# A change to a kernel

A Trainium2 kernel in raw Bass. Each change is traced through the code before it is run; then its result is given, and at the end why.

## The inputs

From the reference program:

~~~python
D_MODEL = 1024
BATCH = 1
SEQ = 512
DEPTH = 1
ATTN_WIDTH = D_MODEL // 2
ATTN_HEAD_DIM = 64
ATTN_QK_DIM = ATTN_HEAD_DIM // 2
ATTN_HEADS = ATTN_WIDTH // ATTN_HEAD_DIM
POOL_WIDTH = D_MODEL // 4
POOL_WINDOWS = (2, 4, 8, 16)
POOL_GROUPS = len(POOL_WINDOWS)
POOL_GROUP_DIM = POOL_WIDTH // POOL_GROUPS
CONV_WIDTH = D_MODEL // 4
CONV_GROUPS = 4
CONV_K = 3
MIX_WIDTH = ATTN_WIDTH + POOL_WIDTH + CONV_WIDTH
IN_WIDTH = 3 * ATTN_WIDTH + POOL_WIDTH + 3 * CONV_WIDTH
D_FF = ((8 * D_MODEL // 3 + 255) // 256) * 256
Q_BLOCK = 128
EPS = 1e-6
HEAD_DIM = 64
NA_HEADS = 8
NB_HEADS = 8
NB_KV_HEADS = 2
GRID_W = 64
NA_KH_MAX = 8
NA_KW = 16
WIN = 128
BLOCK = 128
ROPE_THETA = 10000.0
D_FF_2 = 2816
WIDTH_A = NA_HEADS * HEAD_DIM
WIDTH_BQ = NB_HEADS * HEAD_DIM
WIDTH_BKV = NB_KV_HEADS * HEAD_DIM
D_IN = 3 * WIDTH_A + WIDTH_BQ + 2 * WIDTH_BKV + 2 * D_MODEL
_drawn_inputs = setup_inputs
def setup_inputs(seed=0):
    out = dict(first_inputs(seed))
    for name, value in second_inputs(seed + 1).items():
        if name != "x":
            out[name + "_2"] = value
    return out
def setup_inputs(seed=0):
    import zlib
    import numpy as np
    out = dict(_drawn_inputs(seed))
    spreads = {}
    factors = {'lambda_q1': 8.0,
     'lambda_k1': 8.0,
     'lambda_q2': 5.505,
     'lambda_k2': 8.0,
     'ffn1_norm_2': 6.576,
     'mix_norm_2': 8.0,
     'na_rpb_2': 8.0,
     'sink_logit_2': 8.0,
     'ffn2_norm_2': 19.583,
     'final_norm_2': 7.539}
    for name, (base, spread) in spreads.items():
        noise = np.random.default_rng([zlib.crc32(name.encode()), seed]).standard_normal(out[name].shape)
        drawn = base * np.exp(spread * noise) if base else spread * noise
        out[name] = __import__('jax').numpy.asarray(drawn.astype(out[name].dtype))
    for name, factor in factors.items():
        out[name] = (out[name] * factor).astype(out[name].dtype)
    return out
~~~

## The kernel

This version passes the check below. Parts that the changes do not touch are left out, as marked.

~~~python
from contextlib import ExitStack, contextmanager
import concourse.bass as bass
import numpy as np
from concourse import mybir
P = 128
T = 512
D = 1024
KD = D // P
TT = T // P
FF = 2816
KF = FF // P
HALF = KF // 2
H = 8
DQ1 = 32
DH = 64
GRID = 64
NEAR_ROWS, NEAR_COLS = 8, 16
DR = 2 * NEAR_ROWS - 1
DC = 2 * NEAR_COLS - 1
WIN = 128
EPS = 1e-6
# ... lines 22 to 37 left out
SH1, SC1, GT1, SH2, SC2, GT2 = (KD * j for j in range(6))
N_MOD = 6 * KD
# ... lines 40 to 72 left out
def repeat(eng, times, slopes):
    before = [(c, c.n, s) for c, s in slopes]
    with eng.Fori(0, times) as i:
        for c, _, s in before:
            c.i, c.slope = i, s
        yield i
    for c, n, s in before:
        assert c.n - n == s, (c.n - n, s)
        c.n, c.i = n + s * times, None
def program(nc, ins, out):
    ctx = ExitStack()
    with ctx:
        def sem(name):
            return ctx.enter_context(nc.semaphore(name))
        BASE = 16512
        END = nc.sbuf_usable_end
        area = {"at": BASE}
        def place(name, shape, dt=F32, at=None):
            size = int(np.prod(shape[1:])) * BYTES
            size += -size % 32
            where = area["at"] if at is None else at
            if at is None:
                area["at"] += size
                assert area["at"] <= END, (name, area["at"], END)
            return nc.alloc_sbuf_tensor_at(name, list(shape), dt, offset=where)
        def region(start, limit, items):
            at, got = start, []
            for name, shape, dt in items:
                size = int(np.prod(shape[1:])) * BYTES
                got.append(place(name, shape, dt, at))
                at += size + (-size % 32)
# ... lines 104 to 111 stand in the diff
        w_lo = place("w_lo", [P, 2, HALF * P], F32R)
        ident = place("ident", [P, P])
        turn_m = place("turn_m", [P, P])
        rows = place("rows", [P, P])
        vcol = place("vcol", [P, P])
        modc = place("modc", [P, N_MOD])
        scale1 = place("scale1", [P, KD])
        scale2 = place("scale2", [P, KD])
        gff = place("gff", [P, KD])
        cact = place("cact", [P, KD])
        small = place("small", [P, 32])
# ... lines 123 to 128 left out
        acc = place("acc", [P, 2, T])
        sq = place("sq", [P, 2, 2, T])
        rs = place("rs", [P, T])
        rs_half = place("rs_half", [P, T])
        rs_fin = place("rs_fin", [P, T])
        OVER = area["at"]
        BIG_SIZE = 2 * KF * T * BYTES
        BIG = END - BIG_SIZE
        BIG -= BIG % 32
# ... lines 138 to 153 stand in the diff
            ("v1_lo", [P, TT, T], F32R), ("wt_hi", [P, 2, TT, 2 * P], F32R),
            ("wt_lo", [P, 2, TT, 2 * P], F32R), ("o1", [P, 4, T], F32), ("p1", [P, 3, 2, T], F32),
            ("alibi", [P, 2, 2 * T - P], F32), ("dist", [P, 2 * T - P], F32)])
        y_side = place("y_side", [P, 4, T], F32, at1)
        assert at1 + 4 * T * BYTES <= BIG_END
        (pool_u, pool_s, pool_d, conv_c, conv_u, wpool_bd), _ = region(OVER, BIG, [
            ("pool_u", [P, T + 16], F32), ("pool_s", [P, 2, T + 16], F32), ("pool_d", [P, T], F32),
            ("conv_c", [P, 2, T], F32), ("conv_u", [P, 2, T + 2], F32), ("wpool_bd", [P, 2, P], F32)])
# ... lines 162 to 168 left out
        (qa, ka, va_hi, va_lo, qb, vb_hi, vb_lo, near, wt2_hi, wt2_lo, za, p2), _ = region(BIG2, END, [
            ("qa", [P, 4, T], F32), ("ka", [P, 4, T], F32), ("va_hi", [P, TT, T], F32R),
            ("va_lo", [P, TT, T], F32R), ("qb", [P, 4, T], F32), ("vb_hi", [P, TT, P], F32R),
            ("vb_lo", [P, TT, P], F32R), ("near", [P, 2, DR - 1, GRID], F32),
            ("wt2_hi", [P, 2, TT, 2 * P], F32R), ("wt2_lo", [P, 2, TT, 2 * P], F32R),
            ("za", [P, KD, T], F32), ("p2", [P, 3, T], F32)])
# ... lines 175 to 181 left out
        (t_sa, t_sb, t_m), _ = region(WT_AT + 2 * size4 + KD * T * BYTES, END, [
            (n, [P, T], F32) for n in ("t_sa", "t_sb", "t_m")])
        o_tok = place("o_tok", [P, TT, D], at=BIG)
        psum = ctx.enter_context(nc.psum_tensor("psum", [P, 8, T], F32))
        n_rpb = ins["rpb"].shape[0]
        rpb_rows = nc.dram_tensor("rpb_rows", (GRID, n_rpb), F32, kind="Internal").ap()
        S_V, S_Q0, S_MIX1 = 0, 4, 6
        S_OUT1 = 20
        S_GU = [28, 88, 198]
        S_DN = [72, 132, 242]
# ... lines 192 to 198 stand in the diff
            return HALF if any(a <= s < a + 2 * KD for a in S_DN) else KD
        def pieces_of(s):
# ... lines 201 to 207 stand in the diff
        rows_landed, x_landed, const_landed = sem("rows_landed"), sem("x_landed"), sem("const_landed")
        lam_landed, dist_landed, table_landed = sem("lam_landed"), sem("dist_landed"), sem("table_landed")
        rpb_copied = sem("rpb_copied")
# ... lines 211 to 217 stand in the diff
        lam_exp, lam_prod = sem("lam_exp"), sem("lam_prod")
        cact_set, x_rms, xn_set, mod_set, x_root = sem("cact_set"), sem("x_rms"), sem("xn_set"), sem("mod_set"), sem("x_root")
        h_high, h_ready = sem("h_high"), sem("h_ready")
        v_high = sem("v_high")
        alibi_set, expd, combined, wt_high = sem("alibi_set"), sem("expd"), sem("combined"), sem("wt_high")
        pads_set, pooled, conv_ready, conved, wpool_set = sem("pads_set"), sem("pooled"), sem("conv_ready"), sem("conved"), sem("wpool_set")
        side_set, o_squared, sub_scaled, y_set = sem("side_set"), sem("o_squared"), sem("sub_scaled"), sem("y_set")
        squared, summed, acc_clear = sem("squared"), sem("summed"), sem("acc_clear")
        cols_set, scale_set, root2 = sem("cols_set"), sem("scale_set"), sem("root2")
        scaled_x = sem("scaled_x")
        gate_scaled, gate_act, hid_set, hid_high, hid_ready = (sem(n) for n in (
            "gate_scaled", "gate_act", "hid_set", "hid_high", "hid_ready"))
        x_new = sem("x_new")
        roped, y2_high = sem("roped"), sem("y2_high")
# ... lines 232 to 240 left out
        bank, before, full, free_at = {}, {}, {}, {}
        last_turn, n_full, n_free = {}, [0] * 8, [0] * 8
        def plan(name, b, complete=None, read=None):
            if complete is None:
                n_full[b] += 1
                complete = (filled[b], n_full[b])
            if read is None:
                n_free[b] += 1
                read = (emptied[b], n_free[b])
            bank[name], before[name], full[name], free_at[name] = b, last_turn.get(b), complete, read
            last_turn[b] = name
        def plan_slab(name, b, s, read=None):
            plan(name, b, (w_used, s + 1), read)
        plan("vectors", 7)
        for k in range(KD):
# ... lines 256 to 264 stand in the diff
        plan_slab(("slab", S_Q0 + 1), 6, S_Q0 + 1)
        for u in range(UN1):
            for m in range(2):
# ... lines 268 to 279 stand in the diff
            plan(("sum", name), 6)
            if two:
                plan(("scale", name), 7)
                plan(("scale2", name), 6, read=(scale_set, nth))
            else:
                plan(("scale", name), 7, read=(scale_set, nth))
        def plan_ffn(f):
            for n in range(KF):
# ... lines 288 to 293 stand in the diff
        for n in range(KD):
            plan_slab(("out1", n), 4 + n % 2, S_OUT1 + n, (x_new, NEW_X["out1"] + n + 1))
        plan_scale("ffn0", 1)
# ... lines 297 to 327 left out
        def along(value, n, i=None, step=1):
# ... lines 329 to 332 left out
        N_CONSTS = 7
# ... lines 334 to 344 left out
        def wait_filled(eng, name, n=None, i=None, step=1):
            key = name if n is None else (*name, n)
            s_, v = full[key]
            if i is not None:
                v = along(lambda m: full[(*name, m)][1], n, i, step)
            eng.wait_ge(s_, v)
            return bank[key]
        def wait_emptied(eng, name):
            eng.wait_ge(*free_at[name])
        block = ctx.enter_context(nc.Block())
        @block.tensor
        def _(pe):
            def bank_of(name):
                return bank[name]
            def take(name, n=None, i=None, step=1):
                key = name if n is None else (*name, n)
                if i is not None:
                    key = (*name, n)
                    assert before[key] == (*name, n - step)
                    pe.wait_ge(free_at[key][0], along(lambda m: free_at[(*name, m)][1], n - step, i, step))
                elif before[key] is not None:
                    pe.wait_ge(*free_at[before[key]])
                return bank[key]
# ... lines 368 to 386 left out
            pe.transpose(psum[:, 7, 0:N_ROWS], rows[0:N_ROWS, :], ident[0:N_ROWS, 0:N_ROWS]).then_inc(filled[7], 1)
            pe.wait_ge(x_landed, 16 * TT)
            for src, name in ((x_tok, "x"), (xn_tok, "xn")):
                for k in range(KD):
                    if name == "xn" and k == 0:
                        pe.wait_ge(xn_set, TT)
                    b = take((name, k))
                    for i in range(TT):
# ... lines 395 to 421 stand in the diff
                    b = take(("v1", i)) if s == S_V else i
                    for j in range(2):
                        k = 2 * (s - S_V) + j
# ... lines 425 to 429 left out
                last.then_inc(w_used, 1)
            def whole(name, s, xs=hs, ready=None):
# ... lines 432 to 434 left out
                last.then_inc(w_used, 1)
# ... lines 436 to 446 left out
            for t in range(UN1 + 4):
# ... lines 448 to 461 left out
                if 0 <= u < UN1:
# ... lines 463 to 466 left out
                    last.then_inc(filled[b], 1)
                if t >= 5 and t % 2:
# ... lines 469 to 475 left out
                    b = take(("o1", g))
                    for kt in range(TT):
# ... lines 478 to 483 stand in the diff
                    for c2, src in enumerate((pool_d, pool_t)):
                        b = take(("pool", c2))
                        pe.matmul(psum[:, b, :], wpool_bd[:, c2, :], src[:, :], start=True, stop=True)\
                          .then_inc(filled[b], 1)
            b = take("sub_sum")
            pe.wait_ge(consts_set, N_CONSTS)
            for c in range(4):
                pe.wait_ge(o_squared, c + 1)
                for i in range(TT):
# ... lines 493 to 498 stand in the diff
                for i in range(TT):
                    for j in range(2):
                        at = 8 * i + 2 * c + j
                        last = pe.matmul(psum[DH * j:DH * j + DH, b, P * i:P * i + P],
                                         rsub[:, at:at + 1].to_broadcast([P, DH]), ident[:, :], start=True, stop=True)
                last.then_inc(filled[b], 1)
            ys = YS
            def out_proj(key, s0, xs, js, ready):
                def two(n0, i=None):
                    for n in (n0, n0 + 1):
                        await_slab(s0 + n, i, 2)
                        b = take((key,), n, i, 2)
                        chunk(psum[:, b, :], s0 + n, js, xs, ready).then_inc(w_used, 1)
# ... lines 512 to 532 left out
            def ffn(f, between):
                s0 = S_GU[f]
                h0 = 8 * GEN[f"ffn{f}"]
                def pair(n, i=None):
                    for key, sl in (("gate", 0), ("up", 1)):
                        await_slab(s0 + 2 * n + sl, i, 2)
                        b = take((key, f), n, i)
                        chunk(psum[:, b, :], s0 + sl, range(KD), hs, (h_ready, h0)).then_inc(w_used, 1)
                        if n == 0 and sl == 0:
                            between()
                def down_pair(n0, i=None):
                    for n in (n0, n0 + 1):
                        for half in range(2):
                            s = S_DN[f] + 2 * n + half
                            await_slab(s, i, 4)
                            b = take(("down", f), n, i, 2) if half == 0 else bank_of(("down", f, n))
                            ks = range(HALF * half, HALF * half + HALF)
                            chunk(psum[:, b, :], s, range(HALF), [(hid_hi[:, k, :], hid_lo[:, k, :]) for k in ks],
                                  (hid_ready, KF * f + HALF * half), half == 0, half == 1).then_inc(w_used, 1)
                pair(0)
# ... lines 553 to 558 stand in the diff
            ffn(0, lambda: None)
            def scale_ffn1():
                token_sums("ffn1", "down0", 2)
                spread(("scale", "ffn1"), 8, 2)
                spread(("scale2", "ffn1"), 4, 3)
# ... lines 564 to 670 left out
            for i in range(TT):
                for half in range(2):
# ... lines 673 to 677 left out
                    last.then_inc(filled[b], 1)
        @block.sync
        def _(sp):
# ... lines 681 to 699 stand in the diff
            def load(s, src, j0=0, j1=KD, n=P):
                sp.dma_start(raw(s, j0, j1, n), src).then_inc(raw_landed[s % 2], 16)
            w1 = ins["w_in"][0].rearrange("(k p) n -> p k n", p=P)
# ... lines 703 to 711 left out
            def columns(s0, w):
                src = w.rearrange("(k p) n -> p k n", p=P)
# ... lines 714 to 717 left out
            def ffn(f, w_gate, w_up, w_down):
                gate, up = (w.rearrange("(k p) n -> p k n", p=P) for w in (w_gate, w_up))
                with repeat(sp, KF, []) as i:
                    for n, src in enumerate((gate, up)):
                        free(S_GU[f] + n, i, 2)
                        load(S_GU[f] + n, src[:, :, bass.ds(i * P, P)])
                down = w_down.rearrange("(k p) n -> p k n", p=P)
                with repeat(sp, KD, []) as i:
                    for n in range(2):
                        free(S_DN[f] + n, i, 2)
                        load(S_DN[f] + n, down[:, HALF * n:HALF * n + HALF, bass.ds(i * P, P)], 0, HALF)
# ... lines 729 to 763 left out
            for i in range(TT):
                for side in tok_set:
                    sp.wait_ge(side, i + 1)
                sp.dma_start(out[0, P * i:P * i + P, :], o_tok[:, i, :]).then_inc(out_landed, 16)
            sp.wait_ge(out_landed, 16 * TT)
        @block.scalar
        def _(act):
            act.dma_start(ident[:, :], ins["k_ident"]).then_inc(const_landed, 16)
            act.dma_start(turn_m[:, :], ins["k_turn"]).then_inc(const_landed, 16)
            for name, n in VECTORS:
                r = ROW_OF[name]
                act.dma_start(rows[r:r + n, :], ins[name]).then_inc(rows_landed, 16)
            for n, name in enumerate(("lambda_q1", "lambda_q2", "lambda_k1", "lambda_k2")):
                act.dma_start(lamrow[:, DQ1 * n:DQ1 * n + DQ1], ins[name].to_broadcast([P, DQ1]))\
                   .then_inc(lam_landed, 16)
            act.dma_start(sink, ins["sink_logit_2"].to_broadcast([P, H])).then_inc(lam_landed, 16)
            act.dma_start(dist[:, :], ins["k_dist"]).then_inc(dist_landed, 16)
            for c in range(2):
                act.dma_start(count_sb[c], ins["k_count"][:, c, :]).then_inc(count_landed, 16)
            def split_high(s, i=None, step=1):
                act.wait_ge(raw_landed[s % 2], along(lambda m: landed_at[m], s, i, step))
                if s >= 2:
                    act.wait_ge(w_used, s - 1 if i is None else i * step + s - 1)
                n = tiles_of(s) * P
                act.activation(w_hi[:, s % 2, 0:n], w_raw[:, s % 2, 0:n], ACT.Identity).then_inc(w_high, 1)
            wait_emptied(act, "vectors")
            c0 = ROW_OF["c"]
            act.activation(cact[:, :], vcol[:, c0:c0 + KD], ACT.Silu).then_inc(cact_set, 1)
            act.wait_ge(x_landed, 16 * TT)
            for i in range(TT):
                if i:
                    act.wait_ge(x_rms, i)
                act.activation(junk[:, :], x_tok[:, i, :], ACT.Square, accum_out=rcol[:, i:i + 1]).then_inc(x_rms, 1)
            act.wait_ge(x_rms, TT)
            act.wait_ge(consts_set, N_CONSTS)
            act.activation(rcol[:, 4:8], rcol[:, 0:4], ACT.Sqrt, bias=eps, scale=1.0 / D).then_inc(x_root, 1)
            act.wait_ge(lam_prod, 1)
            act.activation(lamrow[:, 194:196], lamrow[:, 192:194], ACT.Exp).then_inc(lam_exp, 1)
# ... lines 802 to 813 stand in the diff
                               scale=scale1[:, k:k + 1]).then_inc(h_high, 1)
                if k == 0:
                    split_high(0)
            def alibi_table(h):
# ... lines 818 to 820 left out
                else:
                    act.wait_ge(dist_landed, 16)
# ... lines 823 to 917 left out
            def out_chunks(phase, s0, col=None):
                with repeat(act, KD // 2, []) as i:
                    for n in range(2):
# ... lines 921 to 923 left out
                        if col is not None:
                            next_h(n, i, 2, col_of(col, n, i, 2))
                        square(n, i)
            out_chunks("out1", S_OUT1)
            def root(name):
# ... lines 929 to 934 stand in the diff
                               scale=scale2[:, k:k + 1]).then_inc(h_high, 1)
            def ffn(f, between, down, last=False):
                s0 = S_GU[f]
                def pair(n, i=None):
                    split_high(s0 + 2 * n + 1, i, 2)
                    if n == 0:
                        between()
                    if f == 0:
                        b = wait_filled(act, ("gate", f), n, i)
                        act.activation(t_silu[:, :], psum[:, b, :], ACT.Silu).then_inc(gate_act, 1)
                    else:
                        v = KF * (f - 1) + n + 1
                        act.wait_ge(gate_scaled, v if i is None else i + v)
                        act.activation(t_silu[:, :], t_gate[:, :], ACT.Silu).then_inc(gate_act, 1)
                    split_high(s0 + 2 * n + 2, i, 2)
                    v = KF * f + n + 1
                    act.wait_ge(hid_set, v if i is None else i + v)
                    act.activation(hid_hi[:, slot_of(n, i), :], t_hid[:, :], ACT.Identity).then_inc(hid_high, 1)
                pair(0)
                with repeat(act, KF - 2, []) as i:
                    pair(1, i)
                pair(KF - 1)
                def down_pair(n0, i=None):
                    for n in (n0, n0 + 1):
                        s = S_DN[f] + 2 * n
                        wait_summed(f"down{f}", n, i, 2 if f == 0 else 1)
                        split_high(s + 1, i, 4)
                        if not (last and n == KD - 1):
                            split_high(s + 2, i, 4)
                        down(n, i)
                with repeat(act, KD // 2 - 1, []) as i:
                    down_pair(0, i)
                down_pair(KD - 2)
            def down0(n, i):
# ... lines 969 to 999 left out
            for t in range(UN2 + 5):
# ... lines 1001 to 1019 left out
                if t < UN2:
                    windowed, _, _, _, head, kts = unit2(t)
# ... lines 1022 to 1050 left out
        def _(dve):
            steps = Count()
            def done(ins_):
# ... lines 1054 to 1060 stand in the diff
            dve.tensor_copy(vcol[:, 0:N_ROWS], psum[:, b, 0:N_ROWS]).then_inc(emptied[b], 1)
            dve.wait_ge(lam_landed, 80)
            done(dve.tensor_tensor(lamrow[:, 128:192], lamrow[:, 0:64], lamrow[:, 64:128], ALU.mult))
            dve.tensor_reduce(lamrow[:, 192:194], lamrow[:, 128:192].rearrange("p (a d) -> p a d", a=2),
                              mybir.AxisListType.X, ALU.add).then_inc(lam_prod, 1)
            dve.tensor_scalar(neg_sink, sink, -1.0, None, ALU.mult).then_inc(lam_set, 1)
            dve.wait_ge(lam_exp, 1)
            dve.scalar_tensor_tensor(out=neg_lam, in0=lamrow[:, 195:196], scalar=-LAMBDA_INIT, in1=lamrow[:, 194:195],
                                     op0=ALU.add, op1=ALU.subtract).then_inc(lam_set, 1)
            dve.wait_ge(emptied[7], 1)
            s0 = ROW_OF["g_subln"]
            dve.tensor_scalar(sub8[:, :], vcol[:, s0:s0 + 4], 1.0 - LAMBDA_INIT, None, ALU.mult).then_inc(lam_set, 1)
            g0, f0 = ROW_OF["g_final"], ROW_OF["ffn1_norm_2"]
            dve.tensor_tensor(gff[:, :], vcol[:, g0:g0 + KD], vcol[:, f0:f0 + KD], ALU.mult).then_inc(lam_set, 1)
            dve.wait_ge(x_root, 1)
            done(dve.reciprocal(rcol[:, 8:12], rcol[:, 4:8]))
            for i in range(TT):
                dve.tensor_scalar(xn_tok[:, i, :], x_tok[:, i, :], rcol[:, 8 + i:9 + i], None, ALU.mult).then_inc(xn_set, 1)
# ... lines 1079 to 1090 stand in the diff
                dve.tensor_tensor(w_lo[:, s % 2, 0:n], w_raw[:, s % 2, 0:n], w_hi[:, s % 2, 0:n].bitcast(F32),
                                  ALU.subtract).then_inc(w_ready, 1)
# ... lines 1093 to 1099 stand in the diff
                                       ALU.mult, ALU.add))
                low(h_lo[:, k, :], hm[:, m, :], h_hi[:, k, :], k)
                if k == 0:
# ... lines 1103 to 1105 left out
            for i in range(TT):
                b = bank[("v1", i)]
                dve.wait_ge(v_high, i + 1)
                dve.tensor_tensor(v1_lo[:, i, :], psum[:, b, :], v1_hi[:, i, :].bitcast(F32), ALU.subtract)\
                   .then_inc(emptied[b], 1)
# ... lines 1111 to 1116 stand in the diff
                    j = t // 2 - 1
                    kind, c = KINDS1[j]
                    if kind == "xc":
# ... lines 1120 to 1122 left out
                        dve.tensor_tensor(conv_u[:, c, 1:T + 1], psum[:, b, :], conv_c[:, c, :], ALU.mult)\
                           .then_inc(emptied[b], 1)
                    elif kind == "bg":
                        dve.wait_ge(conved, c + 1)
                        b = wait_filled(dve, ("slab", S_MIX1 + j))
                        dve.tensor_tensor(y_side[:, 2 + c, :], psum[:, b, :], conv_c[:, c, :], ALU.mult)\
                           .then_inc(emptied[b], 1)
# ... lines 1130 to 1148 left out
                if 0 <= u < UN1:
# ... lines 1150 to 1155 left out
                    dve.scalar_tensor_tensor(out=p1[:, n, 0, :], in0=p1[:, n, 0, :], scalar=st[:, 4:5],
                                             in1=p1[:, n, 1, :], op0=ALU.mult, op1=ALU.add).then_inc(combined, 1)
                if t == UN1:
                    for n, c in enumerate((2, 3)):
                        low(h_lo[:, 4 + c, :], y_side[:, c, :], h_hi[:, 4 + c, :], 8 + n)
            for c in range(2):
# ... lines 1162 to 1167 stand in the diff
                dve.scalar_tensor_tensor(out=k1[:, c, :], in0=o1[:, c, :], scalar=sub8[:, c:c + 1], in1=psum[:, b, :],
                                         op0=ALU.mult, op1=ALU.mult).then_inc(y_set, 1)
                dve.wait_ge(y_set, c + 1)
# ... lines 1171 to 1173 left out
            def wait_new(phase, n, i, step):
                v = NEW_X[phase] + n + 1
                dve.wait_ge(x_new, v if i is None else i * step + v)
            def add_gated(name, phase, n, i, gt):
                b = wait_filled(dve, name, n, i, 2)
                at = slot_of(n, i, 2)
                dve.scalar_tensor_tensor(out=x[:, at, :], in0=psum[:, b:b + 1, :], scalar=modc[:, slot_of(gt + n, i, 2)],
                                         in1=x[:, at, :], op0=ALU.mult, op1=ALU.add).then_inc(x_new, 1)
                wait_new(phase, n, i, 2)
            def next_low(phase, gen, n, i, col):
# ... lines 1184 to 1186 left out
                dve.scalar_tensor_tensor(out=h_lo[:, at, :], in0=x[:, at, :], scalar=col, in1=h_hi[:, at, :].bitcast(F32),
                                         op0=ALU.mult, op1=ALU.subtract).then_inc(h_ready, 1)
# ... lines 1189 to 1192 left out
            def token_scale(name):
                wait_emptied(dve, ("sum", name))
                dve.reciprocal(rcol[:, 4:8], rcol[:, 0:4]).then_inc(cols_set, 1)
            def take_scale(name):
                b = wait_filled(dve, ("scale", name))
                dve.tensor_copy(rs[:, :], psum[:, b, :]).then_inc(scale_set, 1)
                dve.wait_ge(*free_at[("scale", name)])
# ... lines 1200 to 1205 stand in the diff
                dve.tensor_tensor(hm[:, k % 2, :], x[:, k, :], rs[:, :], ALU.mult).then_inc(scaled_x, 1)
                dve.wait_ge(scaled_x, k + 1)
                dve.wait_ge(h_high, 8 * GEN["ffn0"] + k + 1)
                done(dve.tensor_scalar(hm[:, k % 2, :], hm[:, k % 2, :], scale2[:, k:k + 1],
                                       modc[:, SH2 + k:SH2 + k + 1], ALU.mult, ALU.add))
                low(h_lo[:, k, :], hm[:, k % 2, :], h_hi[:, k, :], 8 * GEN["ffn0"] + k)
            def ffn(f, between, before_down, down, last=False):
                s0 = S_GU[f]
                def pair(n, i=None):
                    split_low(s0 + 2 * n + 1, i, 2)
                    if n == 0:
                        between()
                    if f:
                        b = wait_filled(dve, ("gate", f), n, i)
                        dve.tensor_tensor(t_gate[:, :], psum[:, b, :], rs[:, :], ALU.mult).then_inc(gate_scaled, 1)
                    split_low(s0 + 2 * n + 2, i, 2)
                    v = KF * f + n + 1
                    dve.wait_ge(gate_act, v if i is None else i + v)
                    b = wait_filled(dve, ("up", f), n, i)
                    dve.tensor_tensor(t_hid[:, :], psum[:, b, :], t_silu[:, :], ALU.mult).then_inc(hid_set, 1)
                    dve.wait_ge(hid_set, v if i is None else i + v)
                    dve.wait_ge(hid_high, v if i is None else i + v)
                    at = slot_of(n, i)
                    dve.tensor_tensor(hid_lo[:, at, :], t_hid[:, :], hid_hi[:, at, :].bitcast(F32), ALU.subtract)\
                       .then_inc(hid_ready, 1)
                pair(0)
                with repeat(dve, KF - 2, []) as i:
                    pair(1, i)
                pair(KF - 1)
                before_down()
                def down_pair(n0, i=None):
                    for n in (n0, n0 + 1):
                        s = S_DN[f] + 2 * n
                        split_low(s + 1, i, 4)
                        if not (last and n == KD - 1):
                            split_low(s + 2, i, 4)
                        down(n, i)
                with repeat(dve, KD // 2 - 1, []) as i:
                    down_pair(0, i)
                down_pair(KD - 2)
# ... lines 1246 to 1252 stand in the diff
                dve.wait_ge(cols_set, 2)
                done(dve.tensor_tensor(rcol[:, 12:16], ms2[:, :], rcol[:, 8:12], ALU.mult))
                dve.tensor_tensor(rcol[:, 12:16], rcol[:, 12:16], rcol[:, 8:12], ALU.mult).then_inc(root2, 1)
                dve.wait_ge(root2, 2)
                done(dve.reciprocal(rcol[:, 4:8], rcol[:, 0:4]))
                dve.tensor_tensor(rcol[:, 4:8], rcol[:, 4:8], rcol[:, 8:12], ALU.mult).then_inc(cols_set, 1)
                b = wait_filled(dve, ("scale", "ffn1"))
                dve.tensor_copy(rs_fin[:, :], psum[:, b, :]).then_inc(emptied[b], 1)
                b = wait_filled(dve, ("scale2", "ffn1"))
                dve.tensor_copy(rs[:, :], psum[:, b, :]).then_inc(scale_set, 1)
                dve.wait_ge(*free_at[("scale2", "ffn1")])
                done(dve.tensor_scalar(rs_half[:, :], rs[:, :], 0.5, None, ALU.mult))
            def final_norm():
                for k in range(KD):
                    last = dve.scalar_tensor_tensor(out=x[:, k, :], in0=x[:, k, :], scalar=vcol[:, g0 + k:g0 + k + 1],
# ... lines 1268 to 1295 left out
            for i in range(TT):
                last = dve.scalar_tensor_tensor(out=vb_lo[:, i, :], in0=psum[:, b, P * i:P * i + P],
# ... lines 1298 to 1322 left out
            for t in range(UN2 + 5):
                if t < UN2 and t % 4 == 0:
                    split_low(S_MIX2 + t // 4 + 1)
                if 4 <= t <= UN2 and t % 4 == 0:
# ... lines 1327 to 1331 left out
                    else:
                        dst = ka[:, j // 2, :] if j < 8 else za[:, j - 8, :]
# ... lines 1334 to 1415 left out
        def _(pool):
            steps = Count()
            def done(ins_):
# ... lines 1419 to 1424 stand in the diff
            for g in range(4):
                r = DH * (g % 2)
                pool.dma_start(wpool_bd[r:r + DH, g // 2, r:r + DH], ins["w_pool"][0, g]).then_inc(wpool_landed, 16)
            done(pool.memset(pool_u[:, :], 0.0))
# ... lines 1429 to 1431 left out
            pool.memset(small[:, 24:25], 0.0).then_inc(wpool_set, 1)
# ... lines 1433 to 1436 left out
            for c, dst in enumerate((pool_d, pool_t)):
# ... lines 1438 to 1444 left out
                for half in range(2):
                    r = slice(DH * half, DH * half + DH)
# ... lines 1447 to 1452 stand in the diff
                taps = [vcol[:, w0 + 2 * j + c:w0 + 2 * j + c + 1] for j in range(3)]
                done(pool.tensor_scalar(conv_c[:, c, :], conv_u[:, c, 0:T], taps[0], None, ALU.mult))
                for j in (1, 2):
                    done(pool.tensor_scalar(pool_s[:, 0, 0:T], conv_u[:, c, j:T + j], taps[j], None, ALU.mult))
                    last = pool.tensor_tensor(conv_c[:, c, :], conv_c[:, c, :], pool_s[:, 0, 0:T], ALU.add)
# ... lines 1458 to 1461 left out
            def sums(phase, clear, kinds=1):
                if clear:
                    wait_filled(pool, ("sum", clear))
                    done(pool.memset(acc[:, 0:kinds, :], 0.0))
                else:
                    pool.memset(acc[:, 0:kinds, :], 0.0).then_inc(summed, SUM0)
                    pool.wait_ge(summed, SUM0)
                with repeat(pool, KD // 2, []) as i:
                    for n in range(2):
                        for m in range(kinds):
                            v = SQUARES[phase] + kinds * n + m + 1
# ... lines 1473 to 1479 stand in the diff
                pool.dma_start(dst[:, :], ins[name]).then_inc(table_landed, 16)
            sums("down1", "ffn1")
            pool.wait_ge(x_new, NEW_X["down1"] + KD)
            pool.dma_start(cos_sb[:, :], ins["k_cos"]).then_inc(table_landed, 16)
            def near_load(h):
                for odd in range(2):
                    at = PAD + h * DR * DC + (1 - odd) * DC + NEAR_COLS - 1
                    src = bass.AP(tensor=rpb_rows.tensor, offset=at, ap=[[n_rpb - 1, GRID], [DC, DR - 1], [1, GRID]])
                    pool.dma_start(near[GRID * odd:GRID * odd + GRID, h % 2, :, :], src).then_inc(near_landed[h % 2], 16)
# ... lines 1489 to 1501 left out
def kernel(**inputs):
# ... lines 1503 to 1516 left out
    ins = {k[3:]: nc.dram_tensor(k, v.shape, mybir.dt.from_np(v.dtype), kind="ExternalInput").ap()
# ... lines 1518 to 1522 left out
~~~

## The check

Each version is built for the chip and then run in the instruction-level simulator with its race detector on. The run must end, and the outputs must be finite and agree with the reference within bounds. A version can fail by a data race, a semaphore race, a deadlock, NaN or inf, wrong values, a read of memory that it has not written, or a refusal by the build. The simulator fills memory that was never written with NaN and refuses most reads of bytes that still belong to an earlier tile.

## Change 1, to the kernel above

~~~diff
--- before.py
+++ after.py
@@ -104,8 +104,10 @@
                 assert at <= limit, (name, at, limit)
             return got, at
         x = place("x_res", [P, KD, T])
+        x_tok = place("x_tok", [P, TT, D], at=area["at"])
         o_scaled = place("o_scaled", [P, KD, T], at=area["at"])
         h_hi = place("h_hi", [P, KD, T], F32R)
+        xn_tok = place("xn_tok", [P, TT, D], at=area["at"])
         h_lo = place("h_lo", [P, KD, T], F32R)
         w_raw = place("w_raw", [P, 2, HALF * P])
         w_hi = place("w_hi", [P, 2, HALF * P], F32R)
@@ -138,16 +140,16 @@
         BIG_END = BIG + BIG_SIZE
         eps = small[:, 0:1]
         mean_d = small[:, 1:2]
-        one = small[0:1, 2:3]
+        one_col = small[:, 2:3]
         neg_lam = small[:, 3:4]
         sink = small[:, 4:12]
         neg_sink = small[:, 14:22]
         mean_h = small[:, 12:14]
         (hid_hi, hid_lo), _ = region(BIG, BIG_END, [("hid_hi", [P, KF, T], F32R), ("hid_lo", [P, KF, T], F32R)])
         (t_gate, t_silu, t_hid), _ = region(OVER, BIG, [(n, [P, T], F32) for n in ("t_gate", "t_silu", "t_hid")])
-        (x_tok, xn_tok, xn_t, mod_row), at0 = region(BIG, BIG_END, [
-            ("x_tok", [P, TT, D], F32), ("xn_tok", [P, TT, D], F32), ("xn_t", [P, KD, T], F32),
-            ("mod_row", [1, N_MOD * P], F32)])
+        (xn_t, ada_w), _ = region(BIG, BIG_END, [("xn_t", [P, KD, T], F32), ("ada_w", [P, 4, KD * T], F32)])
+        ada_row = sq[:, :, :, :].rearrange("p a b t -> p a (b t)")
+        mod_acc = acc[:, :, :].rearrange("p a t -> p (a t)")
         (junk, hm), _ = region(OVER, BIG, [("junk", [P, D], F32), ("hm", [P, 2, T], F32)])
         (q1, k1, v1_hi, v1_lo, wt_hi, wt_lo, o1, p1, alibi, dist), at1 = region(BIG, BIG_END, [
             ("q1", [P, 4, T], F32), ("k1", [P, 4, T], F32), ("v1_hi", [P, TT, T], F32R),
@@ -192,7 +194,7 @@
         S_PROJ2, S_QB, S_MIX2 = 148, 154, 158
         S_MERGE, S_OUT2 = 174, 190
         N_SLABS = 258
-        N_ADA = N_MOD
+        MOD_STEP = {10: GT1 // KD, 22: SH2 // KD}
         UN1, UN2 = 32, 64
         N_MIX1 = S_OUT1 - S_MIX1
         def tiles_of(s):
@@ -201,7 +203,7 @@
             if S_QB <= s < S_QB + 4:
                 return 2
             return 3 if S_MERGE <= s < S_OUT2 and s % 2 else 1
-        landed_at, total = [], [N_ADA // 2 * 16] * 2
+        landed_at, total = [], [0, 0]
         for s_ in range(N_SLABS):
             total[s_ % 2] += 16 * pieces_of(s_)
             landed_at.append(total[s_ % 2])
@@ -211,7 +213,10 @@
         wpool_landed, count_landed, out_landed = sem("wpool_landed"), sem("count_landed"), sem("out_landed")
         raw_landed = [sem("raw_landed0"), sem("raw_landed1")]
         near_landed = [sem("near_landed0"), sem("near_landed1")]
-        ada_used, w_high, w_ready, w_used = sem("ada_used"), sem("w_high"), sem("w_ready"), sem("w_used")
+        ada_landed = [sem(f"ada_landed{j}") for j in range(4)]
+        row_landed = [sem("row_landed0"), sem("row_landed1")]
+        mod_summed = sem("mod_summed")
+        w_high, w_ready, w_used = sem("w_high"), sem("w_ready"), sem("w_used")
         filled = [sem(f"bank_filled{b}") for b in range(8)]
         emptied = [sem(f"bank_emptied{b}") for b in range(8)]
         consts_set, lam_set = sem("consts_set"), sem("lam_set")
@@ -256,9 +261,7 @@
             plan(("x", k), k % 4)
         for k in range(KD):
             plan(("xn", k), 4 + k % 3)
-        for r in range(N_ADA // 4):
-            plan(("ada", r), r % 2, (ada_used, 4 * r + 4))
-        plan("mod", 7)
+        plan(("mod", 0), 7)
         for i in range(TT):
             plan_slab(("v1", i), i, S_V + 3)
         plan_slab(("slab", S_Q0), 7, S_Q0)
@@ -268,12 +271,15 @@
                 plan(("s1", u, m), 2 * (u % 2) + m)
             plan(("t1", u), 4 + u % 2)
         for g in range(UN1 // 2):
+            if 2 * g + 4 in MOD_STEP:
+                plan(("mod", MOD_STEP[2 * g + 4]), 6)
             plan(("o1", g), 6)
         for s_ in range(S_MIX1, S_OUT1):
             plan_slab(("slab", s_), 7, s_)
         plan(("pool", 0), 0)
         plan(("pool", 1), 1)
         plan("sub_sum", 7)
+        plan(("mod", SC2 // KD), 7)
         for c in range(4):
             plan(("sub", c), c, read=(y_set, c + 1))
         def plan_scale(name, nth, two=False):
@@ -288,6 +294,8 @@
                 m, s = KF * f + n + 1, S_GU[f] + 2 * n
                 plan_slab(("gate", f, n), 4 if n == 0 else 0, s, (gate_scaled, m - KF) if f else (gate_act, m))
                 plan_slab(("up", f, n), 5 if n == 0 else 1, s + 1, (hid_set, m))
+            if f == 0:
+                plan(("mod", GT2 // KD), 7)
             for n in range(KD):
                 plan_slab(("down", f, n), 2 + n % 2, S_DN[f] + 2 * n + 1,
                           (t_set, KD * (f - 1) + n + 1) if f else (x_new, NEW_X["down0"] + n + 1))
@@ -395,27 +403,22 @@
                         last = pe.transpose(psum[:, b, P * i:P * i + P], src[:, i, P * k:P * k + P], ident[:, :])
                     last.then_inc(filled[b], 1)
             pe.wait_ge(cact_set, 1)
-            def ada_rows(i=None):
-                for r in range(2):
-                    b = take(("ada",), r, None) if i is None else take(("ada",), r + 2, i, 2)
-                    for q in range(4):
-                        sl = (4 * r + q) % 2
-                        landed = 16 * ((4 * r + q) // 2 + 1)
-                        pe.wait_ge(raw_landed[sl], landed if i is None else i * 64 + 64 + landed)
-                        for k in range(KD):
-                            last = pe.matmul(psum[0:1, b, P * q:P * q + P], cact[:, k:k + 1],
-                                             w_raw[:, sl, P * k:P * k + P], start=k == 0, stop=k == KD - 1)
-                        last.then_inc(ada_used, 1)
-            ada_rows()
-            with repeat(pe, N_ADA // 8 - 1, []) as i:
-                ada_rows(i)
-            wait_emptied(pe, ("ada", N_ADA // 4 - 2))
-            wait_emptied(pe, ("ada", N_ADA // 4 - 1))
-            b = take("mod")
-            pe.wait_ge(consts_set, N_CONSTS)
-            for n in range(N_MOD):
-                last = pe.matmul(psum[:, b, n:n + 1], mod_row[0:1, P * n:P * n + P], one, start=True, stop=True)
+            b = take(("mod", 0))
+            for n in range(2 * KD):
+                if n % 4 == 0:
+                    pe.wait_ge(ada_landed[n // 4], 16)
+                for k in range(KD):
+                    at = T * k + P * (n % 4)
+                    last = pe.matmul(psum[:, b, n:n + 1], ada_w[:, n // 4, at:at + P], cact[:, k:k + 1],
+                                     start=k == 0, stop=k == KD - 1)
             last.then_inc(filled[b], 1)
+            def mod_columns(j):
+                pe.wait_ge(consts_set, N_CONSTS)
+                pe.wait_ge(mod_summed, j - 1)
+                b = take(("mod", j))
+                for n in range(KD):
+                    last = pe.matmul(psum[:, b, n:n + 1], mod_acc[:, P * n:P * n + P], one_col, start=True, stop=True)
+                last.then_inc(filled[b], 1)
             for s in range(S_V, S_V + 4):
                 await_slab(s)
                 for i in range(TT):
@@ -478,6 +481,8 @@
                         last = three(psum[:, b, 0:2 * P], v1_hi[:, kt, P * c:P * c + P], v1_lo[:, kt, P * c:P * c + P],
                                      wt_hi[:, g % 2, kt, :], wt_lo[:, g % 2, kt, :], kt == 0, kt == TT - 1)
                     last.then_inc(filled[b], 1)
+                if t in MOD_STEP:
+                    mod_columns(MOD_STEP[t])
                 if t == UN1:
                     pe.wait_ge(wpool_set, 1)
                     pe.wait_ge(pooled, 2)
@@ -493,6 +498,7 @@
                     last = pe.matmul(psum[:, b, 8 * i + 2 * c:8 * i + 2 * c + 2], q1[:, c, P * i:P * i + P], mean_h,
                                      start=True, stop=True)
             last.then_inc(filled[b], 1)
+            mod_columns(SC2 // KD)
             pe.wait_ge(sub_scaled, 1)
             for c in range(4):
                 b = take(("sub", c))
@@ -553,6 +559,8 @@
                 pair(1)
                 with repeat(pe, KF - 2, []) as i:
                     pair(2, i)
+                if f == 0:
+                    mod_columns(GT2 // KD)
                 down_pair(0)
                 with repeat(pe, KD // 2 - 1, []) as i:
                     down_pair(2, i)
@@ -681,19 +689,11 @@
             for i in range(TT):
                 sp.dma_start(x_tok[:, i, :], ins["x"][0, P * i:P * i + P, :]).then_inc(x_landed, 16)
             ada = ins["w_ada"][0].rearrange("(k p) n -> p k n", p=P)
-            for s in range(2):
-                sp.dma_start(w_raw[:, s, 0:KD * P].rearrange("p (k n) -> p k n", k=KD),
-                             ada[:, :, P * s:P * s + P]).then_inc(raw_landed[s], 16)
-            with repeat(sp, N_ADA // 2 - 1, []) as i:
-                for s in range(2):
-                    src = ada[:, :, bass.ds(i * 2 * P + P * (s + 2), P)]
-                    sp.wait_ge(ada_used, i * 2 + s + 1)
-                    sp.dma_start(w_raw[:, s, 0:KD * P].rearrange("p (k n) -> p k n", k=KD), src)\
-                      .then_inc(raw_landed[s], 16)
+            for j in range(4):
+                sp.dma_start(ada_w[:, j, :].rearrange("p (k n) -> p k n", k=KD), ada[:, :, T * j:T * j + T])\
+                  .then_inc(ada_landed[j], 16)
             def free(s, i=None, step=1):
-                if s < 2:
-                    sp.wait_ge(ada_used, N_ADA - 1 + s)
-                else:
+                if s >= 2:
                     sp.wait_ge(w_ready, s - 1 if i is None else i * step + s - 1)
             def raw(s, j0=0, j1=KD, n=P):
                 return w_raw[:, s % 2, j0 * P:j1 * P].rearrange("p (k n) -> p k n", n=n)
@@ -802,12 +802,7 @@
             for k in range(KD):
                 b = wait_filled(act, ("x", k))
                 act.activation(x[:, k, :], psum[:, b, :], ACT.Identity).then_inc(emptied[b], 1)
-            with repeat(act, N_ADA // 8, []) as i:
-                for r in range(2):
-                    b = wait_filled(act, ("ada",), r, i, 2)
-                    act.activation(mod_row[0:1, bass.ds(i * 8 * P + 4 * P * r, 4 * P)], psum[0:1, b, :], ACT.Identity)\
-                       .then_inc(emptied[b], 1)
-            act.wait_ge(mod_set, 2)
+            act.wait_ge(mod_set, 1)
             for k in range(KD):
                 wait_emptied(act, ("xn", k))
                 act.activation(h_hi[:, k, :], xn_t[:, k, :], ACT.Identity, bias=modc[:, SH1 + k:SH1 + k + 1],
@@ -929,6 +924,7 @@
                 b = wait_filled(act, ("sum", name))
                 act.activation(rcol[:, 0:4], psum[:, b, 0:4], ACT.Sqrt, bias=eps).then_inc(emptied[b], 1)
             root("ffn0")
+            act.wait_ge(mod_set, 2)
             for k in range(KD):
                 act.wait_ge(scaled_x, k + 1)
                 act.activation(h_hi[:, k, :], hm[:, k % 2, :], ACT.Identity, bias=modc[:, SH2 + k:SH2 + k + 1],
@@ -1054,7 +1050,7 @@
                 ins_.then_inc(dve_step, 1)
                 steps.n += 1
                 dve.wait_ge(dve_step, steps.now())
-            for at, value in ((eps, EPS), (mean_d, 1.0 / D), (one, 1.0), (small[0:DH, 12:13], 1.0 / DH),
+            for at, value in ((eps, EPS), (mean_d, 1.0 / D), (one_col, 1.0), (small[0:DH, 12:13], 1.0 / DH),
                               (small[DH:P, 12:13], 0.0), (small[0:DH, 13:14], 0.0), (small[DH:P, 13:14], 1.0 / DH)):
                 dve.memset(at, value).then_inc(consts_set, 1)
             b = wait_filled(dve, "vectors")
@@ -1079,12 +1075,16 @@
             for k in range(KD):
                 b = wait_filled(dve, ("xn", k))
                 dve.tensor_copy(xn_t[:, k, :], psum[:, b, :]).then_inc(emptied[b], 1)
-            b = wait_filled(dve, "mod")
-            dve.tensor_tensor(modc[:, :], psum[:, b, 0:N_MOD], vcol[:, 0:N_MOD], ALU.add).then_inc(emptied[b], 1)
-            wait_emptied(dve, "mod")
-            for dst, at, g in ((scale1, SC1, "g_mix"), (scale2, SC2, "g_ffn")):
+            def mod_group(j, n):
+                b = wait_filled(dve, ("mod", j))
+                dve.tensor_tensor(modc[:, KD * j:KD * j + n], psum[:, b, 0:n], vcol[:, KD * j:KD * j + n], ALU.add)\
+                   .then_inc(emptied[b], 1)
+                wait_emptied(dve, ("mod", j))
+            def mod_scale(dst, at, g):
                 dve.scalar_tensor_tensor(out=dst[:, :], in0=modc[:, at:at + KD], scalar=1.0,
                                          in1=vcol[:, ROW_OF[g]:ROW_OF[g] + KD], op0=ALU.add, op1=ALU.mult).then_inc(mod_set, 1)
+            mod_group(0, 2 * KD)
+            mod_scale(scale1, SC1, "g_mix")
             def split_low(s, i=None, step=1):
                 dve.wait_ge(w_high, s + 1 if i is None else i * step + s + 1)
                 n = tiles_of(s) * P
@@ -1093,7 +1093,7 @@
             def low(dst, whole_, high, n, i=None, step=1):
                 dve.wait_ge(h_high, n + 1 if i is None else i * step + n + 1)
                 dve.tensor_tensor(dst, whole_, high.bitcast(F32), ALU.subtract).then_inc(h_ready, 1)
-            dve.wait_ge(mod_set, 2)
+            dve.wait_ge(mod_set, 1)
             for k in range(KD):
                 m = k % 2
                 done(dve.tensor_scalar(hm[:, m, :], xn_t[:, k, :], scale1[:, k:k + 1], modc[:, SH1 + k:SH1 + k + 1],
@@ -1111,6 +1111,8 @@
             split_low(5)
             split_low(6)
             for t in range(UN1 + 5):
+                if t - 1 in MOD_STEP:
+                    mod_group(MOD_STEP[t - 1], KD)
                 if t < 2 * N_MIX1 and t % 2 == 0:
                     split_low(S_MIX1 + t // 2 + 1)
                 if 2 <= t <= 2 * N_MIX1 and t % 2 == 0:
@@ -1162,6 +1164,8 @@
                 low(h_lo[:, 4 + c, :], y_side[:, c, :], h_hi[:, 4 + c, :], 10 + c)
             wait_emptied(dve, "sub_sum")
             dve.reciprocal(rsub[:, :], rsub[:, :]).then_inc(sub_scaled, 1)
+            mod_group(SC2 // KD, KD)
+            mod_scale(scale2, SC2, "g_ffn")
             wait_emptied(dve, ("o1", UN1 // 2 - 1))
             for c in range(4):
                 b = wait_filled(dve, ("sub", c))
@@ -1200,6 +1204,7 @@
                 done(dve.tensor_scalar(rs_half[:, :], rs[:, :], 0.5, None, ALU.mult))
             token_scale("ffn0")
             take_scale("ffn0")
+            dve.wait_ge(mod_set, 2)
             for k in range(KD):
                 if k >= 2:
                     dve.wait_ge(h_ready, 8 * GEN["ffn0"] + k - 1)
@@ -1246,7 +1251,7 @@
             def down0(n, i):
                 add_gated(("down", 0), "down0", n, i, GT2)
                 next_low("down0", GEN["ffn1"], n, i, gff[:, slot_of(n, i, 2)])
-            ffn(0, lambda: None, lambda: None, down0)
+            ffn(0, lambda: None, lambda: mod_group(GT2 // KD, KD), down0)
             def scale_ffn1():
                 wait_emptied(dve, ("sum", "ffn1"))
                 dve.reciprocal(rcol[:, 8:12], rcol[:, 0:4]).then_inc(cols_set, 1)
@@ -1419,6 +1424,29 @@
                 ins_.then_inc(pool_step, 1)
                 steps.n += 1
                 pool.wait_ge(pool_step, steps.now())
+            rows_loaded = [0, 0]
+            def mod_row(j, k):
+                pool.dma_start(ada_row[:, k % 2, :], ins["w_ada"][0, P * k:P * k + P, D * j:D * j + D])\
+                    .then_inc(row_landed[k % 2], 16)
+            def mod_products(j):
+                for k in range(KD):
+                    if k + 1 < KD:
+                        mod_row(j, k + 1)
+                    rows_loaded[k % 2] += 16
+                    pool.wait_ge(row_landed[k % 2], rows_loaded[k % 2])
+                    if k == 0:
+                        done(pool.tensor_scalar(mod_acc, ada_row[:, 0, :], cact[:, 0:1], None, ALU.mult))
+                    else:
+                        done(pool.tensor_tensor(ada_row[:, k % 2, :], ada_row[:, k % 2, :],
+                                                cact[:, k:k + 1].to_broadcast([P, D]), ALU.mult))
+                        last = pool.tensor_tensor(mod_acc, mod_acc, ada_row[:, k % 2, :], ALU.add)
+                        if k + 1 < KD:
+                            done(last)
+                last.then_inc(mod_summed, 1)
+                pool.wait_ge(mod_summed, j - 1)
+            mod_row(GT1 // KD, 0)
+            pool.wait_ge(cact_set, 1)
+            mod_products(GT1 // KD)
             pool.dma_start(rpb_rows, ins["rpb"].unsqueeze(0).to_broadcast([GRID, n_rpb])).then_inc(rpb_copied, 16)
             pool.wait_ge(h_ready, KD)
             done(pool.memset(wpool_bd[:, :, :], 0.0))
@@ -1447,6 +1475,9 @@
                     done(pool.tensor_tensor(dst[r, :], pool_s[r, half, 8:8 + T], count_sb[c][r, :], ALU.mult))
                 pool.tensor_tensor(dst[:, :], dst[:, :], pool_u[:, 8:8 + T], ALU.subtract).then_inc(pooled, 1)
                 pool.wait_ge(pooled, c + 1)
+            mod_row(SH2 // KD, 0)
+            wait_filled(pool, ("mod", GT1 // KD))
+            mod_products(SH2 // KD)
             w0 = ROW_OF["conv_w"]
             for c in range(2):
                 wait_emptied(pool, ("slab", S_MIX1 + KINDS1.index(("xc", c))))
@@ -1473,7 +1504,15 @@
                             pool.wait_ge(squared, i * 2 * kinds + v)
                             pool.tensor_tensor(acc[:, m, :], acc[:, m, :], sq[:, n, m, :], ALU.add).then_inc(summed, 1)
                             pool.wait_ge(summed, i * 2 * kinds + v + SUM0)
+            mod_row(SC2 // KD, 0)
+            wait_filled(pool, ("mod", SH2 // KD))
+            mod_products(SC2 // KD)
+            wait_filled(pool, ("mod", SC2 // KD))
             sums("out1", None)
+            mod_row(GT2 // KD, 0)
+            wait_filled(pool, ("sum", "ffn0"))
+            mod_products(GT2 // KD)
+            wait_filled(pool, ("mod", GT2 // KD))
             sums("down0", "ffn0", 2)
             pool.wait_ge(hid_ready, 2 * KF)
             for dst, name in ((sin_sb, "k_sin"), (band, "k_band"), (near_mask, "k_near")):
~~~

### Trace

1. The diff, hunk by hunk.
- `x_tok` is placed at the address of `o_scaled`/`h_hi`, and `xn_tok` at that of `h_lo`. Neither advances `area`.
- `one` becomes `one_col`, 128 partitions.
- The early region at `BIG` becomes `xn_t` plus `ada_w` [P,4,4096]. `ada_row` is a view of `sq`, `mod_acc` a view of `acc`.
- `N_ADA` becomes `MOD_STEP = {10: 2, 22: 3}`, and the `landed_at` totals start at 0.
- Semaphores `ada_landed` x4, `row_landed` x2 and `mod_summed` are added; `ada_used` goes.
- Bank plan: `("mod",0)` on 7, groups 2 and 3 on 6, groups 4 and 5 on 7.
- PE: direct columns for groups 0 and 1, then `mod_columns` at t=10, t=22, after `sub_sum`, and before the down projection of ffn 0.
- SP: four `ada_w` loads; `free` no longer waits for s < 2.
- ACT and DVE: `mod_set` waits are split into 1 and 2, and `mod_group` is called five times.
- Pool: row DMAs and products into `mod_acc` at four places.

2. Placement of `x_tok` and `xn_tok`. `x_tok` is 4·1024·4 = 16384 bytes, and `h_hi` is 8·512·4 = 16384, an exact overlay. Does `h_hi` get written while `x_tok` is read? The first write in ACT follows `act.wait_ge(mod_set, 1)`. DVE raises that after copying every ("xn",k) bank, and PE transposes xn only after its x transposes and `xn_set` at TT. So PE, DVE and ACT readers of `x_tok` are finished. `h_lo` over `xn_tok`: the DVE writer has itself passed `wait_filled(dve, ("xn", k))` for all k. Both close.

3. The region at `BIG`, in byte offsets. `xn_t` is 0..16384. `ada_w` is 4·4096·4 = 65536 bytes, 16384..81920. The limit is 2·22·512·4 = 90112, so the assert holds. Column group j of `ada_w` sits at 16384(1+j); group 3 is 65536..81920.

4. What else lives there? The attention region starts at the same `BIG`:
- `q1` 0..8192, `k1` ..16384
- `v1_hi` ..24576, `v1_lo` ..32768
- `wt_hi` (2·4·256·4 = 8192) ..40960, `wt_lo` ..49152
- `o1` ..57344
- `p1` (3·2·512·4 = 12288) ..69632
- `alibi` (2·896·4 = 7168) ..76800
- `dist` (896·4 = 3584) 76800..80384
- `y_side` 80384..88576

The old early region ended at 3·16384 + 48·128·4 = 73728, below `dist`. The new one ends at 81920, above it. Thus `dist` lies wholly inside `ada_w[:, 3, :]`, at its elements 2816..3711, which is k=5 from column 256 through k=7 up to column 127.

5. Who writes `dist`, and when? ACT: `act.dma_start(dist[:, :], ins["k_dist"]).then_inc(dist_landed, 16)`. It comes among ACT's opening DMAs, with no wait printed before it. The other writer is SP: `sp.dma_start(ada_w[:, j, :]..., ada[:, :, T * j:T * j + T])` with j = 3, after four `x_tok` loads and also with no wait. No semaphore lies between the two queues. The Trainium skill's DMA page says that DMAs from different issuers share the 16 engines and interleave, that nothing orders DMAs across those engines, and that only a completion semaphore gives order. So the two writes of 3584 bytes per partition are unordered.

6. Does a later wait rescue it? PE waits `pe.wait_ge(ada_landed[3], 16)` before reading group 3, which says nothing of `dist_landed`. The printed wait on `dist_landed` is in `alibi_table`, where ACT waits for 16. That wait orders `dist` before its reader, not against SP's write. PE's matmul reads of `ada_w[:, 3, :]` may also meet the `dist` write. Whichever write lands last spoils the other: either the second half of SC1 takes distances for weights at k = 5..7, or the alibi table takes modulation weights for distances. No schedule leaves both contents whole: `dist` is loaded once, and its reader comes in the attention phase, after `ada_w` has been loaded.

7. Other overlaps in the region. `v1_hi` and the later tensors over `ada_w`: V writes follow PE's slab matmuls, which follow the ("mod",0) matmuls on the same engine and need `h_ready` from DVE after the mod copy. The start of `alibi` is behind code left out. `y_side` is written after DVE's mod copy. These appear ordered; `dist` is the exception because its load stands at the very start.

8. SP's first slabs. `free` lets s = 0, 1 load into `w_raw` at once. No earlier user of `w_raw` remains, since `ada_w` replaced it, and totals from 0 match the removed 16-per-load counts. That closes.

9. PE operands. `psum[:, b, n:n+1]` takes `ada_w` as [128,128] stationary and `cact` as [128,1] moving, the contraction over 128 partitions; bank 7 columns 0..15. Each column group finishes its eight k before the next column starts, so a later `start` clears only finished groups. `mod_acc` with `one_col` sums over partitions likewise. Legal.

10. Group counts. `mod_summed` is 1 for j=2, up to 4 for j=5, and PE waits for j−1, which matches. Bank 6: ("mod",2) is planned before g=3, since 2·3+4 = 10; PE issues at t=10 and the o1 group with g=3 at t=11. DVE drains at t=11 through `t - 1 in MOD_STEP`. For 22, g=9, the same. Pool reaches group 3 after `pooled`; the order of its slabs is left out, so no deadlock is claimed.

11. Reuse of `mod_acc` and `ada_row`. Pool waits `wait_filled(pool, ("mod", ...))` before overwriting `mod_acc`. Row k+1 goes to the slot whose product and add of k−1 ended under `done`. Before `sums("out1", None)` Pool waits for group 4; before `sums("down0", ...)`, for group 5. ACT's `out1` squares come after PE's out projection, itself behind the mod columns of groups 2 to 4; its `down0` squares come after PE's down projection, itself behind those of group 5. Closed.

12. Weighing. The build has no refusal in printed lines: sizes pass the asserts and operands are legal. The first fault met is at the program's start, the write-write overlap of `dist` and `ada_w[:, 3, :]` by two unordered DMAs. Wrong values would follow behind it, but the race detector should meet the overlap first. A data race is forecast.

Verdict before the run: it fails with a data race (chance of passing: 4 in 100).

### Result

The version failed with a data race.

~~~text
RaceCondition: Single-core race (core 0)
WRITE(dist_97) without proper synchronization with prior op WRITE(ada_w_85) that updates ada_landed3 to 16, but this WRITE only waited on ada_landed3 >= 0. Both are SDMA packets (numbered per (queue, engine) ring, over the whole run, in the order their producers registered them): prior is packets on HWDGE queue of SP (qSPDynamicHW) engines 0,1,2,3,4,5,6,7,8,9,10,11,12,13,14,15 (#7 on engine 0); current is packets on HWDGE queue of Activation (qActDynamicHW) engines 0,1,2,3,4,5,6,7,8,9,10,11,12,13,14,15 (#19 on engine 0): different DMA queues, and nothing but a waited semaphore orders packets a [cut]
Prior Instruction I-5684 :  SP DMACopy out=[dt.float32@ada_w_85_set+12288:[[16384, 128], [512, 8], [1, 512]]] in=[dt.float32@in_w_ada_set+1536:[[6144, 128], [786432, 8], [1, 512]]] queue=qSPDynamicHW mode=Copy oob_is_err=True cce_op=AluOpType.bypass single_packet=False ant_dge_precooked=True  update:S[ada_landed3]+=16
Current Instruction I-6053 : ACT DMACopy out=[dt.float32@dist_97_set:[[896, 128], [1, 896]]] in=[dt.float32@in_k_dist_set:[[896, 128], [1, 896]]] queue=qActDynamicHW mode=Copy oob_is_err=True cce_op=AluOpType.bypass single_packet=False ant_dge_precooked=True  update:S[dist_landed]+=16
~~~

## Trying a fix

Step 5 found this fault: prior `ada_w_85` is SP's j = 3 load, raising `ada_landed3`; current `dist_97` is ACT's wait-free load. The message is cut after "packets a". The repair tried here holds `dist` until PE has read `ada_w`; `mod_set` at 1 supplies that.

~~~diff
--- before.py
+++ after.py
@@ -778,5 +778,4 @@
                    .then_inc(lam_landed, 16)
             act.dma_start(sink, ins["sink_logit_2"].to_broadcast([P, H])).then_inc(lam_landed, 16)
-            act.dma_start(dist[:, :], ins["k_dist"]).then_inc(dist_landed, 16)
             for c in range(2):
                 act.dma_start(count_sb[c], ins["k_count"][:, c, :]).then_inc(count_landed, 16)
@@ -804,4 +803,5 @@
                 act.activation(x[:, k, :], psum[:, b, :], ACT.Identity).then_inc(emptied[b], 1)
             act.wait_ge(mod_set, 1)
+            act.dma_start(dist[:, :], ins["k_dist"]).then_inc(dist_landed, 16)
             for k in range(KD):
                 wait_emptied(act, ("xn", k))
~~~

PE waits for `ada_landed[3]`, reads `ada_w`, and fills `("mod", 0)`; DVE drains it and raises `mod_set`; only then does ACT load `dist`. Both the write and the reads of `ada_w` are thus behind it. The load still precedes `alibi_table`, and no count or space changes. The opening `count_sb` loads, whose placement is not printed, could hide a similar overlap, and Pool's new place in the conv order could stall; a pass is likelier than not. Chance of passing: 66 in 100.

The patched version passed the check.

The pass confirms that `dist` now follows the reads of `ada_w` in the simulator; it was not run on a chip. The patch cures the fault. It gives up only the `dist` load's place among the opening DMAs, and keeps the change's placement and products. The forecast's doubts about `count_sb` and Pool's order rested on left-out lines, and the check bore out neither.

## Why change 1 failed

By the message and the Trainium skill's DMA page, a waited completion semaphore, not issue order, orders such DMAs. Before the change, placement protected `dist`: the early region ended at 3·16384 + 24576 = 73728, below 76800.

A chip can be harmed: either write may land last. Late weights corrupt `dist`; distances landing between the weights and PE's reads corrupt SC1. Those values were not run.

The trace in hindsight. Steps 4 and 5 decided it, and their byte offsets recount correctly.

Step 6 is false in "No schedule leaves both contents whole": if `dist` lands after PE's group 3 matmuls, those have read good weights and the alibi table later reads good distances. Its sentence "Whichever write lands last spoils the other" is false in the same case, and so is step 12's "Wrong values would follow behind it". Harm depends on timing; the missing order does not.

The patched version settles that the order of banks, `mod_acc` and `ada_row` in steps 10 and 11 passes the check in the simulator. Steps 7 and 10 leaned on left-out lines.

To carry over. When a staging buffer in a shared area grows or moves, recompute its end against every tensor overlaid there, and for each newly covered tensor find its first write, opening DMAs included, and the waits that order it after the buffer's last use, or those that order the buffer's first write after that tensor's last use.
